# A change to a kernel

A Trainium2 kernel in raw Bass. Each change is traced through the code before it is run; then its result is given, and at the end why.

## The inputs

From the reference program:

~~~python
D_MODEL = 2048
BATCH = 1
SEQ = 256
DEPTH = 2
N_A_LAYERS = DEPTH // 2
N_B_LAYERS = DEPTH - N_A_LAYERS
EPS = 1e-6
MOD_INIT = 0.1
N_MOD = 6
CHUNK = 128
SGU_WIDTH = 2 * D_MODEL
SGU_GROUPS = 16
SGU_GROUP_DIM = SGU_WIDTH // SGU_GROUPS
D_FF = 11 * D_MODEL // 4
CONV_W = 3
N_HEADS = 16
HEAD_DIM = D_MODEL // N_HEADS
N_KV = 4
GROUP = N_HEADS // N_KV
N_BRANCH = 3
N_KV_TENSORS = 2 * N_BRANCH
CMP_LEN = 32
CMP_STRIDE = 16
SLC_LEN = 64
SLC_TOPK = 16
N_FORCED_LOCAL = 2
WINDOW = 512
Q_BLOCK = 128
NEG_INF = -1e30
FORCE_BONUS = 1e4
kernel_name = 'yoco_sgu_nsa_hybrid'
~~~

The reference program's inputs, by name, type and shape:

~~~text
x: float32 [1, 256, 2048]
c: float32 [1, 2048]
mod_w: float32 [2, 2048, 12288]
mod_b: float32 [2, 12288]
norm_gain: float32 [2, 2, 2048]
ffn_w_up: float32 [2, 2048, 11264]
ffn_conv_w: float32 [2, 3, 11264]
ffn_conv_b: float32 [2, 11264]
ffn_w_down: float32 [2, 5632, 2048]
sgu_w_in: float32 [1, 2048, 8192]
sgu_v_gain: float32 [1, 4096]
sgu_w_s: float32 [1, 16, 128, 128]
sgu_b_s: float32 [1, 16, 128]
sgu_w_out: float32 [1, 4096, 2048]
kv_gain: float32 [2048]
kv_mod_w: float32 [2048, 4096]
kv_mod_b: float32 [4096]
w_kv: float32 [2048, 3072]
cmp_pos: float32 [2, 32, 128]
cmp_w1: float32 [2, 4096, 128]
cmp_w2: float32 [2, 128, 128]
k_gain: float32 [3, 128]
nsa_w_in: float32 [1, 2048, 2096]
nsa_q_gain: float32 [1, 128]
nsa_w_o: float32 [1, 2048, 2048]
~~~

## The kernel

This version passes the check below. Parts that the changes do not touch are left out, as marked.

~~~python
from contextlib import ExitStack
import numpy as np
import concourse.bass as bass
from concourse import mybir
P = 128
D = 2048
T = 256
KT = D // P
EPS = 1e-6
SGU_W = 2 * D
SGU_G = 16
D_FF = 11 * D // 4
FT = D_FF // P
NH, NKV, HD = 16, 4, 128
GRP = NH // NKV
CMP_LEN, CMP_STRIDE = 32, 16
NCMP = T // CMP_STRIDE - 1
NB = NKV * NCMP
NGATE = 3 * NH
BIG = 1e30
COLS = 512
TPC = COLS // P
KPP = 4
PIECE = KPP * COLS
SUB = PIECE // 2
# ... lines 26 to 46 left out
PAT = {
    "P0": "sssEsEsEsssE",
    "P2": "sssEsEsEsmssEm",
    "P3": "sssEsEsEsmmssEm",
    "D0": "sssEsEsEsEss",
    "D3": "sssEsEsEsmmEssm",
    "F2": "sssEsEsEsEssmm",
# ... lines 54 to 64 stand in the diff
    return QUARTERS * READY_QUARTER + sum(2 if j in GAIN_OF else 1 for j in range(2, k + 1))
def mod_place(m):
    if m < 2 * KT:
        quarter, r = divmod(m, 2 * KT // QUARTERS)
        return r // TPC, TPC * quarter + r % TPC
    return divmod(m, KT)
class Chunk:
    def __init__(self, kind, loc, pattern, source):
        self.kind, self.loc, self.pattern, self.source = kind, loc, pattern, source
        self.tokens = PAT[pattern]
# ... lines 75 to 88 stand in the diff
    for layer in range(2):
        if layer == 1:
            phases.append(("kv", [Chunk(k, j, p, ("kv", j)) for k, j, p in (
                ("kvf", 0, "F3"), ("kvf", 1, "P3"), ("kvf", 2, "P3"), ("kvt", 3, "P3"), ("kvf", 4, "P3"),
                ("kvt", 5, "P3"))]))
            phases.append(("q", [Chunk("q", 0, "F3", ("q", 0))]))
            phases.append(("cmp", [Chunk("cmp", 0, "P0", ("cmp", 0))]))
            phases.append(("q1", [Chunk("q", 1 + i, "P3", ("q", 0)) for i in range(3)]))
            phases.append(("gate", [Chunk("gate", 0, "G1", ("gate", 0))]))
            add("wo", ["dn"], 4, "P3", ("wo", 0))
        for part, (ups, up_pat, dn_pat) in enumerate(
                ((4, "P2", "P3"), (4, "P2", "P3"), (3, "P2", "Q1")) if layer == 0 else
# ... lines 101 to 107 stand in the diff
    count = dict(c=0, G=0, S=0, M=0, zlo=0, zsum=0, tap2=0, tap1=0, conv=0, gated=0, prod=0, ahi=0, alo=0, xup=0,
                 vread=0, moved=0)
    every, mod_end = [], []
    for name, chunks in phases:
        for ch in chunks:
            ch.in_looped = is_looped(name, chunks)
            ch.n = dict(count)
            ch.piece_of, ch.kinds_of = [], []
            halves = 0
            for tok in ch.tokens:
                if tok == "m" or (tok == "s" and halves % 2 == 0):
                    ch.kinds_of.append("m" if tok == "m" else "w")
                halves += tok == "s"
                if tok != "E":
                    ch.piece_of.append(len(ch.kinds_of) - 1)
# ... lines 123 to 134 left out
            count["c"] += 1
            if k in ("ua", "uv", "u", "kvf", "q", "cmp", "gate"):
                count["zlo"] += 1
                count["zsum"] += 1
            if k in ("ua", "uv"):
                count["tap2"] += 1
                count["tap1"] += 1
                count["conv"] += 1
            if k in ("ua", "u"):
                count["gated"] += 1
            if k in ("uv", "u"):
                count["prod"] += 1
                count["ahi"] += 1
                count["alo"] += 1
            if k == "dn":
# ... lines 150 to 163 stand in the diff
        return "xlow", TPC * (ch.n["xup"] + 1)
    return "zsum", ch.n["zsum"] + 1
class At:
    def __init__(self, first, second=None, it=None, back=0):
        self.first, self.second, self.it, self.back = first, second, it, back
    def val(self, f):
# ... lines 170 to 177 left out
def walk(eng, phases, step):
    prev = None
    for name, chunks in phases:
# ... lines 181 to 183 left out
        for i, ch in enumerate(straight):
# ... lines 185 to 193 left out
PHASES, EVERY, TOTAL, MOD_END = plan()
BY_NAME = dict(PHASES)
ORDER = {ch.n["c"]: ch for ch in EVERY}
def build(nc, io, stop=None):
    phases = PHASES
    if stop is not None:
        names = [n for n, _ in PHASES]
        phases = PHASES[:names.index(stop)]
# ... lines 202 to 204 left out
    with ctx:
# ... lines 206 to 223 left out
        temp = sb("temp", [P, 2, TPC * T])
# ... lines 225 to 231 left out
        vstat = sb("vstat", [P, 24])
        pick = sb("pick", [P, 2 * NH - 1])
        eps = sb("eps", [P, 1])
        banks = ctx.enter_context(nc.psum_tensor("banks", [P, 8, 512], F32))
# ... lines 236 to 251 left out
        def sem(name):
            return ctx.enter_context(nc.semaphore(name))
        raw_loaded = [sem(f"raw_loaded{s}") for s in range(RAW_SLOTS)]
        hi_ready = sem("hi_ready")
        stream = sem("stream")
        sub_done = sem("sub_done")
# ... lines 258 to 284 left out
        h_ready = sem("h_ready")
# ... lines 286 to 289 left out
        conv = sem("conv")
        gated = sem("gated")
        prod = sem("prod")
        ahi = sem("ahi")
        alo = sem("alo")
# ... lines 295 to 300 stand in the diff
        vrstd = sem("vrstd")
        vrec = sem("vrec")
        masked = sem("masked")
        wsn = sem("wsn")
        mixed = sem("mixed")
# ... lines 306 to 341 left out
        read_sems = {"vread": vread, "zsum": zsum, "xlow": xlow}
# ... lines 343 to 346 left out
        H_OF = {"head": (SH1_0, SC1_0, True), "up00": (SH2_0, SC2_0, True), "kv": (SH_KV, SC_KV, True),
                "q": (SH1_1, SC1_1, False), "up10": (SH2_1, SC2_1, True)}
        H_ORDER = [n for n, _ in PHASES if n in H_OF]
        STAT_ORDER = [n for n in H_ORDER if H_OF[n][2]]
        FINISHED = {"sgu_o0": [G1_0], "sgu_o1": [SH2_0], "up00": [SC2_0], "dn00": [G2_0],
                    "up01": [SH_KV], "up02": [SC_KV], "kv": [SH1_1, SC1_1], "wo": [G1_1, SH2_1], "up10": [SC2_1],
# ... lines 353 to 355 left out
        PHASE_OF = {}
        for pname, chunks in PHASES:
            for ch in chunks:
                PHASE_OF[id(ch)] = pname
        X_FROM = {"up00": "sgu_o1", "kv": "dn02", "up10": "wo"}
        def h_index(name):
# ... lines 362 to 367 stand in the diff
            else:
                which, value = free_rule(cur.first)
                step = free_rule(cur.second)[1] - value
                value = value - step * (1 + cur.back) + cur.it * step
            eng.wait_ge(read_sems[which], value)
        def stages_at(name, cur, first, e):
            if cur.first.kind == "vh":
# ... lines 375 to 378 left out
        def done_wait(eng, prev):
            eng.wait_ge(sub_done, prev.val(lambda c: c.n["S"] + c.nsub))
# ... lines 381 to 406 left out
        def attention_act(act):
# ... lines 408 to 412 left out
            act.activation(sq_c, kcmp[:, :], ACT.Square).then_inc(cmp_keys_squared, 1)
# ... lines 414 to 419 left out
            act.wait_ge(zsum, BY_NAME["gate"][0].n["zsum"] + 1)
            act.activation(gates_t, gates_t, ACT.Sigmoid).then_inc(gates_ready, 1)
            for i in range(len(UNITS) + 4):
# ... lines 423 to 434 left out
                if 1 <= i <= len(UNITS):
# ... lines 436 to 438 left out
                    for b, (o, n) in enumerate(((0, NCMP), (16, keys), (16 + T, keys))):
                        part = scores(j)[:, o:o + n]
                        last = act.activation(part, part, ACT.Exp, bias=neg_max[:, 3 * j + b:3 * j + b + 1],
                                              accum_out=denom[:, 3 * j + b:3 * j + b + 1])
                    last.then_inc(exp_ready, 1)
# ... lines 444 to 456 left out
        def attention_dve(dve):
# ... lines 458 to 475 left out
            for b, k in ((1, k_slc), (2, k_win)):
                last = dve.scalar_tensor_tensor(
# ... lines 478 to 480 left out
            last.then_inc(keys_normed, 1)
# ... lines 482 to 490 left out
            for i in range(len(UNITS) + 4):
                if i < len(UNITS):
# ... lines 493 to 500 left out
                    dve.scalar_tensor_tensor(out=short, in0=dist[:, 0:NCMP], scalar=-slopes[h], in1=short,
                                             op0=ALU.mult, op1=ALU.add).then_inc(scores_biased, 1)
# ... lines 503 to 534 left out
        def attention_pool(pool):
            for j in range(len(UNITS)):
                keys = P * (UNITS[j][1] + 1)
                pool.wait_ge(coef_ready, j + 1)
                for b, (o, n) in enumerate(((0, NCMP), (16, keys), (16 + T, keys))):
                    part = scores(j)[:, o:o + n]
                    last = pool.tensor_scalar(part, part, coef[:, 3 * j + b:3 * j + b + 1], None, ALU.mult)
                last.then_inc(weights_scaled, 1)
        def attention_pe(pe):
# ... lines 544 to 547 left out
            for g in range(NKV):
                last = pe.matmul(banks[0:NCMP, 6, HD * g:HD * (g + 1)],
                                 cmp_g[:, NB + NCMP * g:NB + NCMP * (g + 1)], small[:, C_W2 + HD:C_W2 + 2 * HD],
                                 start=True, stop=True, skip_group_check=True)
            last.then_inc(cmp_done, 1)
            pe.wait_ge(keys_squared, 1)
            for r in range(2 * NKV):
                last = pe.matmul(banks[0:16, 7, 0:T], pick[:, NH - 1 - r:2 * NH - 1 - r],
                                 squares[:, 4096 + T * r:4096 + T * (r + 1)], start=(r == 0),
                                 stop=(r == 2 * NKV - 1))
            last.then_inc(square_sums, 1)
            pe.wait_ge(cmp_keys_squared, 1)
            pe.matmul(banks[:, 5, 0:NB], ones[:, :], sq_c, start=True, stop=True).then_inc(square_sums, 1)
            pe.wait_ge(zsum, BY_NAME["q1"][-1].n["zsum"] + 1)
            for h in range(NH):
                if h % TPC == 0:
                    pe.wait_ge(queries_squared, h // TPC + 1)
                last = pe.matmul(banks[0:16, 1, 0:T], pick[:, NH - 1 - h:2 * NH - 1 - h],
                                 squares[:, T * h:T * (h + 1)], start=(h == 0), stop=(h == NH - 1))
            last.then_inc(square_sums, 1)
            pe.wait_ge(rms_inverted, 2)
            pe.wait_ge(zsum, BY_NAME["gate"][0].n["zsum"] + 1)
            for r in range(2 * NKV):
                last = pe.matmul(banks[:, 4 + r // 2, T * (r % 2):T * (r % 2 + 1)],
                                 ident[0:16, r:r + 1].to_broadcast([16, P]), r_k, start=True, stop=True,
                                 skip_group_check=True)
            last.then_inc(key_rms_spread, 1)
            pe.wait_ge(rms_inverted, 3)
            for qb in range(2):
                last = pe.transpose(banks[:, 2, 16 * qb:16 * (qb + 1)], r_q[:, P * qb:P * (qb + 1)],
                                    ident[0:16, 0:16])
            last.then_inc(query_rms_turned, 1)
            pe.wait_ge(gates_ready, 1)
            pe.wait_ge(keys_normed, 2)
            for qb in range(2):
                last = pe.transpose(banks[:, 7, NGATE * qb:NGATE * (qb + 1)], gates_t[:, P * qb:P * (qb + 1)],
                                    ident[0:NGATE, 0:NGATE])
            last.then_inc(gates_turned, 1)
# ... lines 586 to 632 left out
        def z_view(prev):
            kind = prev.first.kind
            if kind in ("ua", "uv"):
# ... lines 636 to 638 left out
            if kind == "q":
                o = TPC * T * prev.first.loc
                return q_raw[:, o:o + TPC * T].rearrange("p (j t) -> p j t", j=TPC)
            dst = {0: kc0, 1: vc0, 2: k_slc, 4: k_win}[prev.first.loc]
            return dst.rearrange("p (j t) -> p j t", j=4)
        def local(prev):
            phase = BY_NAME[PHASE_OF[id(prev.first)]]
            c0 = 0 if prev.first.kind == "v" else phase[0].n["c"]
            per = 2 if prev.first.kind in ("ua", "uv") else 1
            return prev.val(lambda c: (c.n["c"] - c0) // per)
        def act_tiles(prev):
# ... lines 650 to 655 stand in the diff
            name = PHASE_OF[id(prev.first)]
            layer, part = int(name[2]), int(name[3])
            k = local(prev)
            base = (C_CONVB + layer * 2 * FT) if tap is None else C_CONVW + (layer * 3 + tap) * 2 * FT
            base += (FT if prev.first.kind == "uv" else 0) + 16 * part + j
            return small[:, base + 4 * k:base + 4 * k + 1] if isinstance(k, int) else \
# ... lines 662 to 665 left out
        def mix_weights(dve):
            dve.wait_ge(vsq, 16)
            dve.tensor_reduce(vstat[:, 16:18], vstat[:, 0:16].rearrange("p (n c) -> p n c", n=2), AX.X, ALU.add) \
                .then_inc(vred, 1)
            dve.wait_ge(vred, 1)
            dve.tensor_scalar(vstat[:, 20:22], vstat[:, 16:18], 1.0 / SGU_W, EPS, ALU.mult, ALU.add) \
# ... lines 672 to 674 left out
            dve.reciprocal(vstat[:, 22:24], vstat[:, 18:20]).then_inc(vrec, 1)
            dve.wait_ge(vrec, 1)
            dve.wait_ge(masked, 1)
            for n in range(2):
                dve.tensor_scalar(w_sn[:, n, :, :], w_sT, vstat[:, 22 + n:23 + n], None, ALU.mult).then_inc(wsn, 1)
        def mix_tiles(dve, g):
            dve.wait_ge(mix_loaded, 32)
            for ct in range(SGU_W // P):
                dve.wait_ge(mixed, ct + 1)
                dve.scalar_tensor_tensor(
# ... lines 685 to 687 left out
                    op0=ALU.mult, op1=ALU.add).then_inc(sv_ready, 1)
        block = ctx.enter_context(nc.Block())
        @block.sync
        def _(sp):
            def first_pieces(slots):
                for s in slots:
                    sp.dma_start(raw[:, s, :], io["stream"][s * P:(s + 1) * P, :]).then_inc(raw_loaded[s], 16)
# ... lines 695 to 700 left out
            with sp.Fori(1, full) as i:
                for s in range(RAW_SLOTS):
                    sp.wait_ge(stream, i * (2 * RAW_SLOTS) + (2 * (s + 1) - 2 * RAW_SLOTS))
                    sp.dma_start(raw[:, s, :], io["stream"][bass.ds(i * (RAW_SLOTS * P) + s * P, P), :]) \
                        .then_inc(raw_loaded[s], 16)
            for g in range(full * RAW_SLOTS, n_pieces):
                sp.wait_ge(stream, 2 * (g - RAW_SLOTS + 1))
                sp.dma_start(raw[:, g % RAW_SLOTS, :], io["stream"][g * P:(g + 1) * P, :]) \
                    .then_inc(raw_loaded[g % RAW_SLOTS], 16)
            last = phases[-1][1]
# ... lines 711 to 717 left out
        def _(act):
# ... lines 719 to 722 left out
            for q in range(QUARTERS):
                if q >= 2:
                    act.wait_ge(x_squares_read, q - 1)
                act.activation(temp[:, q % 2, :], x[:, TPC * q:TPC * (q + 1), :].rearrange("p k t -> p (k t)"),
                               ACT.Square).then_inc(x_squared, 1)
# ... lines 728 to 731 left out
            def split_hi(cur, u, tok):
                off, chunk = cur.first.piece_of[tok], cur.first
                slot = cur.static(lambda c: (c.n["G"] + off) % RAW_SLOTS)
                out = cur.static(lambda c: (c.n["S"] + u) % SPLIT_SLOTS)
                act.wait_ge(raw_loaded[slot], cur.val(lambda c: 16 * ((c.n["G"] + off) // RAW_SLOTS + 1)))
                if cur.second is not None or chunk.n["S"] + u >= SPLIT_SLOTS:
                    act.wait_ge(sub_done, cur.val(lambda c: c.n["S"] + u - SPLIT_SLOTS + 1))
# ... lines 739 to 744 stand in the diff
                    k = STAT_ORDER.index(name)
                    act.wait_ge(xhalf, 3 * k)
                    for j in range(TPC):
                        act.wait_ge(xlow, TPC * BY_NAME[X_FROM[name]][3].n["xup"] + j + 1)
                        act.activation(y4[:, j, :], x[:, 3 * TPC + j, :], ACT.Square).then_inc(squared, 1)
                    act.wait_ge(summed, k + 1)
# ... lines 751 to 755 left out
                for kt in tiles:
                    act.wait_ge(normed, KT * i + kt + 1)
                    act.activation(h_op[:, kt, 0:T], temp8[:, kt % 8, :], ACT.Identity, bias=vec(shift, kt)) \
                        .then_inc(h_hi, 1)
            def evacuate(e, name, cur, prev, first):
                kind = prev.first.kind
                g = group(prev)
                if e == 0 and kind in ("ua", "uv", "u", "kvf", "q", "cmp", "gate"):
                    done_wait(act, prev)
# ... lines 765 to 777 left out
                    act.activation(out, src, ACT.Copy).then_inc(zlo, 1)
# ... lines 779 to 789 left out
                if e == 1 and kind == "u":
                    act.wait_ge(zsum, prev.val(lambda c: c.n["zsum"] + 1))
                    act.activation(gt, y, ACT.Gelu_apprx_tanh).then_inc(gated, 1)
                if e == 3 and kind in ("uv", "u"):
                    act.wait_ge(prod, prev.val(lambda c: c.n["prod"] + 1))
                    act.activation(act_tiles(prev)[:, :, 0:T], y4, ACT.Copy).then_inc(ahi, 1)
                if e == 1 and kind == "cmp":
                    act.wait_ge(zsum, prev.val(lambda c: c.n["zsum"] + 1))
                    act.activation(cmp_g[:, :], cmp_g[:, :], ACT.Gelu_apprx_tanh).then_inc(cmp_gelu, 1)
                if e == 2 and kind == "cmp":
                    act.activation(squares[:, 4096:6144], scratch[:, 4096:6144], ACT.Square).then_inc(keys_squared, 1)
                done_q = 0 if kind == "cmp" else prev.first.loc if kind == "q" and prev.first.loc else None
                if e == 2 and done_q is not None:
                    act.wait_ge(zsum, prev.first.n["zsum"] + 1)
# ... lines 804 to 827 stand in the diff
                    act.activation(dst.rearrange("p (n c) -> p n c", n=2), banks[:, g:g + 2, :], ACT.Copy) \
                        .then_inc(vread, 1)
                if e == 3 and name == "kv" and not first and cur.first.loc in (3, 4):
                    i = cur.first.loc - 3
                    act.wait_ge(blk, i + 1)
                    act.activation(blk_view(i)[:, :, 0:NB], blocks.rearrange("p (l n) -> p l n", l=CMP_LEN),
                                   ACT.Copy).then_inc(blk_hi, 1)
                if e == 3 and first and name == "sgu_u0":
                    act.wait_ge(vmean, 1)
                    act.activation(vstat[:, 18:20], vstat[:, 20:22], ACT.Sqrt).then_inc(vrstd, 1)
                if e == 3 and first and name == "wo":
# ... lines 839 to 850 stand in the diff
                            quarter = cur.first.loc
                            make_h(name, range(TPC * quarter, TPC * (quarter + 1)), first,
                                   READY_QUARTER * (quarter + 1))
                        for stage in stages_at(name, cur, first, e):
                            evacuate(stage, name, cur, prev, first)
                        if first and name in H_OF and name != "head":
                            make_h(name, h_tiles(e), H_OF[name][2] and e == 0, ready_after(H_OF[name][1]))
                        e += 1
            walk(act, phases, step)
        @block.vector
        def _(dve):
# ... lines 862 to 867 left out
            def split_lo(cur, u, tok):
# ... lines 869 to 873 left out
                half = (u % 2) * SUB
                dve.tensor_tensor(w_lo[:, out, 0:n], raw[:, slot, half:half + n], w_hi[:, out, 0:n].bitcast(F32),
                                  ALU.subtract).then_inc(stream, 2 if chunk.kind == "gate" else 1)
            def mod_piece(cur, m, tok):
                off = cur.first.piece_of[tok]
                slot = cur.static(lambda c: (c.n["G"] + off) % RAW_SLOTS)
                dve.wait_ge(raw_loaded[slot], cur.val(lambda c: 16 * ((c.n["G"] + off) // RAW_SLOTS + 1)))
                looped = cur.first.in_looped
                slice_, kt = mod_place(cur.first.n["M"] + m)
                column = KT * slice_ + kt
# ... lines 884 to 887 left out
                dve.tensor_tensor_reduce(raw[:, slot, :], raw[:, slot, :], c_all[:, :], 1.0, 0.0, ALU.mult, ALU.add,
                                         out).then_inc(stream, 2)
                of_chunk = cur.first.kinds_of.count("m")
                if m == of_chunk - 1:
                    if looped:
                        dve.wait_ge(stream, cur.val(lambda c: 2 * (c.n["G"] + off + 1)))
                        first_column = cur.val(lambda c: c.n["M"])
# ... lines 895 to 900 stand in the diff
                    if MOD_END[k]["moved"]:
# ... lines 902 to 908 stand in the diff
                    .then_inc(mod_ready, 1)
                if k in GAIN_OF:
                    g = C_GAIN + KT * GAIN_OF[k] + lo
                    dve.wait_ge(mod_ready, ready - 1)
                    dve.scalar_tensor_tensor(out=out, in0=out, scalar=1.0, in1=small[:, g:g + n], op0=ALU.add,
# ... lines 914 to 917 left out
            def make_h(name, tiles, fresh, ready):
                i = h_index(name)
                shift, scale, _ = H_OF[name]
# ... lines 921 to 928 left out
                def norm(kt):
                    if kt >= 8:
                        dve.wait_ge(h_ready, KT * i + kt - 7)
                    elif i:
                        dve.wait_ge(h_ready, KT * i)
                    dve.scalar_tensor_tensor(out=temp8[:, kt % 8, :], in0=x[:, kt, :], scalar=vec(scale, kt),
                                             in1=rstd[:, :], op0=ALU.mult, op1=ALU.mult).then_inc(normed, 1)
                def low(kt):
                    dve.wait_ge(h_hi, KT * i + kt + 1)
                    dve.scalar_tensor_tensor(out=h_op[:, kt, T:HILO], in0=temp8[:, kt % 8, :],
                                             scalar=vec(shift, kt), in1=h_op[:, kt, 0:T].bitcast(F32),
                                             op0=ALU.add, op1=ALU.subtract).then_inc(h_ready, 1)
# ... lines 941 to 946 left out
            def evacuate(e, name, cur, prev, first):
# ... lines 948 to 951 left out
                if e == 0 and kind in ("ua", "uv", "u", "kvf", "q", "cmp", "gate"):
# ... lines 953 to 959 left out
                    dve.tensor_tensor(out, src, out, ALU.add).then_inc(zsum, 1)
                if e == 1 and kind in ("ua", "uv"):
                    dve.wait_ge(zeroed, 1)
                    for j in range(TPC):
                        dve.wait_ge(tap2, prev.val(lambda c: TPC * c.n["tap2"]) + j + 1)
                        dve.scalar_tensor_tensor(
                            out=y4[:, j, :], in0=zpad[:, j, 1:1 + T], scalar=conv_col(prev, 1, j),
                            in1=y4[:, j, :], op0=ALU.mult, op1=ALU.add).then_inc(tap1, 1)
                    for j in range(TPC):
                        dve.wait_ge(tap1, prev.val(lambda c: TPC * c.n["tap1"]) + j + 1)
                        last = dve.scalar_tensor_tensor(
                            out=y4[:, j, :], in0=zpad[:, j, 0:T], scalar=conv_col(prev, 0, j),
                            in1=y4[:, j, :], op0=ALU.mult, op1=ALU.add)
                    last.then_inc(conv, 1)
                whole = first and name in H_OF
                if kind == "dn" and (e == 0 or e == 1 and not whole):
# ... lines 976 to 980 left out
                    for part, j in UPDATES["all" if whole else e]:
# ... lines 982 to 985 left out
                        else:
                            done_wait(dve, prev)
                        kt = TPC * prev.first.loc + j
                        dve.scalar_tensor_tensor(
                            out=x[:, kt, :], in0=banks[:, g + j, T * part:T * (part + 1)], scalar=vec(gate, kt),
                            in1=x[:, kt, :], op0=ALU.mult, op1=ALU.add).then_inc(xlow if part else xup, 1)
                if kind == "uv" and first and e == 2:
# ... lines 993 to 995 left out
                if kind == "uv" and first and e == 3:
# ... lines 997 to 1000 left out
                if e == 3 and first and name == "sgu_u0":
                    mix_weights(dve)
                if e == 3 and first and name == "wo":
                    attention_dve(dve)
            def step(name, cur, prev, first):
                u = m = e = 0
# ... lines 1007 to 1012 stand in the diff
                        m += 1
                        if name == "head" and first and m == 6:
                            invert_rms(0)
                    else:
                        if first and e == 0:
                            for k in FINISHED.get(name, []):
                                mod_vector(k)
                        if name == "head":
                            if first:
                                dve.wait_ge(small_loaded, 16)
                            for k in (SH1_0, SC1_0):
                                mod_vector(k, cur.first.loc)
                            quarter = cur.first.loc
                            make_h(name, range(TPC * quarter, TPC * (quarter + 1)), first,
                                   READY_QUARTER * (quarter + 1))
# ... lines 1028 to 1038 left out
        def _(pool):
# ... lines 1040 to 1043 left out
            def sum_squares(k, q):
# ... lines 1045 to 1048 left out
                pool.wait_ge(xlow, TPC * (BY_NAME[X_FROM[name]][q].n["xup"] + 1))
# ... lines 1050 to 1056 left out
                pool.tensor_tensor(gt[:, 512:1024], y[:, 0:512], y[:, 512:1024], ALU.add).then_inc(xhalf, 1)
                pool.wait_ge(xhalf, n + 1)
                pool.tensor_tensor(gt[:, 256:512], gt[:, 512:768], gt[:, 768:1024], ALU.add).then_inc(xquarter, 1)
# ... lines 1060 to 1062 left out
                else:
                    pool.tensor_tensor(gt[:, 0:256], gt[:, 0:256], gt[:, 256:512], ALU.add).then_inc(xsum, 1)
# ... lines 1065 to 1067 left out
            def step(name, cur, prev, first):
                kind = prev.first.kind if prev else None
                if kind == "u" or kind == "uv" and not first:
# ... lines 1071 to 1074 left out
                    else:
                        half = int(PHASE_OF[id(prev.first)][-1])
# ... lines 1077 to 1088 left out
                if name == "kv" and not first and cur.first.loc in (3, 4):
                    i = cur.first.loc - 3
                    src = (kc0, vc0)[i]
                    pool.wait_ge(zsum, BY_NAME["kv"][i].n["zsum"] + 1)
                    if i:
                        pool.wait_ge(blk_lo, 1)
                    else:
                        pool.wait_ge(h_ready, KT * (h_index("kv") + 1))
                    for g in range(NKV):
                        token = src[:, g * T:(g + 1) * T].rearrange("p (n l) -> p l n", l=CMP_STRIDE)
                        for part in range(2):
                            c0 = C_POS + CMP_LEN * i + CMP_STRIDE * part
                            last = pool.tensor_tensor(
# ... lines 1102 to 1106 left out
                    last.then_inc(blk, 1)
# ... lines 1108 to 1114 left out
        def _(pe):
            def operand_wait(name, u):
# ... lines 1117 to 1120 left out
                if name in H_OF and name != "head":
                    pe.wait_ge(h_ready, KT * h_index(name) + 2 * (u + 1))
# ... lines 1123 to 1128 left out
                elif name.startswith("sgu_o"):
                    pe.wait_ge(alo, BY_NAME["sgu_u" + name[-1]][need - 1].n["alo"] + 1)
# ... lines 1131 to 1136 left out
            for q in range(QUARTERS):
                pe.wait_ge(x_squared, q + 1)
                for j in range(TPC):
                    last = pe.matmul(banks[:, 0, 0:T], ones[:, :], temp[:, q % 2, T * j:T * (j + 1)],
                                     start=(q == 0 and j == 0), stop=(q == QUARTERS - 1 and j == TPC - 1))
                last.then_inc(summed if q == QUARTERS - 1 else x_squares_read, 1)
            def step(name, cur, prev, first):
# ... lines 1144 to 1150 left out
                if first and name in H_OF and H_OF[name][2] and name != "head":
# ... lines 1152 to 1154 left out
                    for j in range(TPC):
                        pe.wait_ge(squared, TPC * (k - 1) + j + 1)
                        last = pe.matmul(banks[:, 0, 0:T], ones[:, :], y[:, T * j:T * (j + 1)], start=False,
                                         stop=(j == TPC - 1))
                    last.then_inc(summed, 1)
                operand = h_op if name in ("head", "sgu_v", "sgu_u0", "sgu_u1", "kv", "q", "q1", "gate") or \
                    name.startswith("up") else act_op
                u = 0
                for tok, t in enumerate(cur.first.tokens):
                    if t != "s":
                        continue
                    off = cur.first.piece_of[tok]
                    slot = cur.static(lambda c: (c.n["S"] + u) % SPLIT_SLOTS)
                    pe.wait_ge(stream, cur.val(lambda c: 2 * (c.n["G"] + off) + u % 2 + 1))
                    if first:
# ... lines 1170 to 1177 stand in the diff
                            for k in range(2):
# ... lines 1179 to 1188 stand in the diff
                        lo = w_lo[:, slot, 0:KT * NGATE].rearrange("p (k c) -> p k c", k=KT)
                        for kt in range(KT):
                            pe.matmul(banks[0:NGATE, g, :], hi[:, kt, :], operand[:, kt, :], start=(kt == 0),
                                      stop=False, skip_group_check=True)
                            last = pe.matmul(banks[0:NGATE, g, 0:T], lo[:, kt, :], operand[:, kt, 0:T],
                                             start=False, stop=(kt == KT - 1), skip_group_check=True)
                    elif kind == "cmp":
                        hi = w_hi[:, slot, :].rearrange("p (l c) -> p l c", l=8)
                        lo = w_lo[:, slot, :].rearrange("p (l c) -> p l c", l=8)
                        i = u // 4
                        for k in range(8):
                            row = 8 * (u % 4) + k
                            rows = blk_view(i)[:, row, :]
                            pe.matmul(banks[:, g + i, 0:2 * NB], hi[:, k, :], rows, start=(row == 0), stop=False,
                                      skip_group_check=True)
                            last = pe.matmul(banks[:, g + i, 0:NB], lo[:, k, :], rows[:, 0:NB], start=False,
                                             stop=(row == CMP_LEN - 1), skip_group_check=True)
                    else:
                        hi = w_hi[:, slot, :].rearrange("p (k c) -> p k c", k=2)
                        lo = w_lo[:, slot, :].rearrange("p (k c) -> p k c", k=2)
                        last_kt = 2 * cur.first.nsub - 1
                        for j in range(TPC):
                            for k in range(2):
                                kt = 2 * u + k
                                pe.matmul(banks[:, g + j, :], hi[:, k, P * j:P * (j + 1)], operand[:, kt, :],
                                          start=(kt == 0), stop=False, skip_group_check=True)
                                last = pe.matmul(banks[:, g + j, 0:T], lo[:, k, P * j:P * (j + 1)],
                                                 operand[:, kt, 0:T], start=False, stop=(kt == last_kt),
                                                 skip_group_check=True)
                            if kind == "dn" and u == cur.first.nsub - 1 and j < TPC - 1:
                                last.then_inc(tile_done, 1)
                    last.then_inc(sub_done, 1)
                    u += 1
            def mix_pe(g):
                pe.wait_ge(vread, 8)
                for ct in range(SGU_W // P):
                    if ct >= 4:
                        pe.wait_ge(sv_ready, ct - 3)
                    for n in range(2):
                        if ct == 0:
                            pe.wait_ge(wsn, n + 1)
                        last = pe.matmul(banks[:, g + ct % 4, P * n:P * (n + 1)], sv[:, ct, P * n:P * (n + 1)],
                                         w_sn[:, n, ct // 2, :], start=True, stop=True, skip_group_check=True)
                    last.then_inc(mixed, 1)
                pe.wait_ge(sv_ready, SGU_W // P)
            walk(pe, phases, step)
def stream_pieces(a):
# ... lines 1236 to 1242 left out
    def weights(ch):
        s, i = ch.source, ch.loc
        if s not in cache:
# ... lines 1246 to 1260 left out
            elif s[0] == "kv":
# ... lines 1262 to 1265 left out
                cache[s] = cut(a["nsa_w_o"][0])
            elif s[0] == "cmp":
                cache[s] = a["cmp_w1"].reshape(2, 2, 16, P, HD).transpose(0, 1, 3, 2, 4).reshape(1, 4, P, PIECE)
            elif s[0] == "gate":
                g = a["nsa_w_in"][0][:, D:].reshape(KT, P, NGATE).transpose(1, 0, 2).reshape(P, KT * NGATE)
                cache[s] = np.zeros((1, 1, P, PIECE), np.float32)
# ... lines 1272 to 1278 stand in the diff
            return w[ch.loc]
        return w[i]
    for _, chunks in PHASES:
        for ch in chunks:
            g, m, q = ch.n["G"], ch.n["M"], 0
            w = weights(ch) if ch.source else None
            for kind in ch.kinds_of:
                if kind == "m":
                    slice_, kt = mod_place(m)
                    name, block = MODS[slice_]
                    o = D * block + P * kt
# ... lines 1290 to 1339 left out
~~~

## The check

Each version is built for the chip and then run in the instruction-level simulator with its race detector on. The run must end, and the outputs must be finite and agree with the reference within bounds. A version can fail by a data race, a semaphore race, a deadlock, NaN or inf, wrong values, a read of memory that it has not written, or a refusal by the build. The simulator fills memory that was never written with NaN and refuses most reads of bytes that still belong to an earlier tile. The race detector takes semaphore waits and drains, with what follows from them, as order. Queue order serves between TensorE's matmuls and transposes, except in the row-tile case below; on another engine it does not order a compute instruction's write after an earlier compute instruction's read, whatever the distance. It also counts as data races, when nothing orders them, two engines on one PSUM bank and 32-partition quadrant, reads included; two matmuls from different row tiles of one tiling mode into one bank and quadrant; and two Pool instructions in which different Q7 cores both read or both write the same 16 partitions, the cores being counted from each operand's start partition. A wait on an engine's compute instruction covers its earlier compute instructions. Most reads of SBUF or PSUM bytes last written under another tensor's name are refused, padding included.

## Change 1, to the kernel above

~~~diff
--- before.py
+++ after.py
@@ -54,11 +54,21 @@
     "F3": "sssEsEsEsEssmmm",
     "Q0": "sssEEsEsEs",
     "Q1": "sssEEsEsEsm",
-    "H0": "mmmmmmmmE" + 4 * "ssmm",
-    "H": "E" + 4 * "ssmm",
-    "H3": "Essssssss",
+    "H0": "mmmmmmmmE" + 4 * "ssm",
+    "H": 4 * "ssm",
+    "HE": "E" + 4 * "ssm",
     "G1": "smmE",
 }
+HALF_SETS = [(0, 0, "H0"), (1, 0, "H"), (1, 1, "HE"), (0, 1, "H"), (0, 2, "HE"), (1, 2, "H"), (1, 3, "HE"),
+             (0, 3, "H")]
+RUN_ENDS = [0, 2, 4, 6, 7]
+RUN_STARTS = [0, 1, 3, 5, 7]
+EVACUATE_V, FINISH_V = {}, {}
+for run, hs in enumerate(RUN_ENDS):
+    for i in range(4):
+        for table_, at in ((EVACUATE_V, 8 * hs + 2 * i + 4), (FINISH_V, 8 * hs + 2 * i + 5)):
+            key = ("head", at // 8, at % 8) if at < 64 else ("sgu_u0", 0, at - 64)
+            table_.setdefault(key, []).append((run, hs, i))
 QUARTERS = 4
 READY_QUARTER = 3
 def ready_after(k):
@@ -75,14 +85,15 @@
         self.nsub = self.tokens.count("s")
         self.n = {}
 def is_looped(name, chunks):
-    return len(chunks) >= 6 and name != "kv"
+    return len(chunks) >= 6 and name not in ("kv", "head")
 def plan():
     phases = []
     def add(name, kinds, count, pattern, source):
         phases.append((name, [Chunk(kinds[i % len(kinds)], i // len(kinds), pattern, source)
                               for i in range(count)]))
-    phases.append(("head", [Chunk("vh", i, p, ("sgu_v", 0)) for i, p in enumerate(("H0", "H", "H", "H3"))]))
-    phases.append(("sgu_v", [Chunk("v", 4 + i, "P3", ("sgu_v", 0)) for i in range(4)]))
+    phases.append(("head", [Chunk("vh", quarter, p, ("sgu_v", 0)) for _, quarter, p in HALF_SETS]))
+    for hs, ch in enumerate(phases[0][1]):
+        ch.hs, ch.half = hs, HALF_SETS[hs][0]
     for half in range(2):
         add(f"sgu_u{half}", ["u"], 4, "P3", ("sgu_u", half))
         add(f"sgu_o{half}", ["dn"], 4, "P3", ("sgu_out", half))
@@ -101,7 +112,8 @@
                 ((4, "P2", "P0"), (4, "P0", "P0"), (3, "P0", "Q0"))):
             add(f"up{layer}{part}", ["ua", "uv"], 2 * ups, up_pat, ("up", layer, part))
             if part == 0:
-                phases[-1][1][0] = Chunk("ua", 0, "F2", ("up", layer, part))
+                phases[-1][1][0] = Chunk("ua", 0, "F3", ("up", layer, part))
+                phases[-1][1][1] = Chunk("uv", 0, "P3", ("up", layer, part))
             add(f"dn{layer}{part}", ["dn"], 4, dn_pat, ("down", layer, part))
             if dn_pat in ("P0", "P3"):
                 phases[-1][1][0] = Chunk("dn", 0, "D" + dn_pat[1], ("down", layer, part))
@@ -150,14 +162,12 @@
                 count["xup"] += 1
             if k in ("v", "kvt"):
                 count["vread"] += 1
-            if k == "vh" and ch.loc == QUARTERS - 1:
-                count["vread"] += 4
+            if k == "vh":
+                count["vread"] += 1
             every.append(ch)
     assert count["M"] == len(MODS) * KT
     return phases, every, count, mod_end
 def free_rule(ch):
-    if ch.kind == "vh":
-        return "vread", {2: 1, 3: 3}[ch.loc]
     if ch.kind in ("v", "kvt"):
         return "vread", ch.n["vread"] + 1
     if ch.kind == "dn":
@@ -295,6 +305,8 @@
         xup = sem("xup")
         xlow = sem("xlow")
         vread = sem("vread")
+        v_copied = sem("v_copied")
+        v_added = sem("v_added")
         vsq = sem("vsq")
         vred = sem("vred")
         vmean = sem("vmean")
@@ -362,6 +374,9 @@
             return H_ORDER.index(name)
         def free_wait(eng, cur):
             if cur.first.kind == "vh":
+                return
+            if PHASE_OF[id(cur.first)] == "sgu_u0" and cur.first.loc < 2:
+                eng.wait_ge(v_added, 10 + 2 * cur.first.loc)
                 return
             if cur.second is None:
                 which, value = free_rule(ORDER[cur.first.n["c"] - 2])
@@ -650,6 +665,8 @@
             k = local(prev)
             return act_op[:, TPC * k:TPC * k + TPC, :] if isinstance(k, int) else \
                 act_op[:, bass.ds(k * TPC, TPC), :]
+        def v_bank(i, n):
+            return banks[:, 2 * i + n, :].rearrange("p (c t) -> p c t", t=P)
         def v_tiles(k, n):
             return sv[:, 4 * k:4 * k + 4, P * n:P * (n + 1)]
         def conv_col(prev, tap, j):
@@ -739,6 +756,30 @@
                 n = KT * NGATE if chunk.kind == "gate" else SUB
                 half = (u % 2) * SUB
                 act.activation(w_hi[:, out, 0:n], raw[:, slot, half:half + n], ACT.Copy).then_inc(hi_ready, 1)
+            def evacuate_v(run, hs, i):
+                k = 4 * BY_NAME["head"][hs].half + i
+                if run < 2:
+                    act.wait_ge(sub_done, 8 * hs + 2 * i + 2)
+                    for n in range(2):
+                        last = act.activation(v_tiles(k, n), v_bank(i, n), ACT.Copy)
+                    last.then_inc(v_copied, 1)
+                if run >= 3:
+                    act.wait_ge(v_added, 4 * (run - 2) + i + 1)
+                    for n in range(2):
+                        last = act.activation(v_tiles(k, n), v_tiles(k, n), ACT.Gelu_apprx_tanh)
+                    last.then_inc(vread, 1)
+            def square_v(run, hs, i):
+                if run < 3:
+                    return
+                k = 4 * BY_NAME["head"][hs].half + i
+                done = 4 * (run - 3) + i
+                act.wait_ge(h_ready, KT)
+                act.wait_ge(vread, done + 1)
+                for n in range(2):
+                    if done:
+                        act.wait_ge(vsq, 2 * done + n - 1)
+                    act.activation(temp[:, n, 0:COLS].rearrange("p (c t) -> p c t", t=P), v_tiles(k, n),
+                                   ACT.Square, accum_out=vstat[:, k + 8 * n:k + 8 * n + 1]).then_inc(vsq, 1)
             def make_h(name, tiles, fresh, ready):
                 i = h_index(name)
                 if fresh and name != "head":
@@ -804,24 +845,6 @@
                     o = TPC * T * done_q
                     act.activation(squares[:, o:o + TPC * T], q_raw[:, o:o + TPC * T], ACT.Square) \
                         .then_inc(queries_squared, 1)
-                v_chunks = [(prev.first.n["c"], g)] if kind == "v" else \
-                    [(k, 2 * k) for k in range(4)] if kind == "vh" and prev.first.loc == QUARTERS - 1 else []
-                if e == 0 and v_chunks:
-                    done_wait(act, prev)
-                    for k, bank in v_chunks:
-                        for n in range(2):
-                            last = act.activation(v_tiles(k, n),
-                                                  banks[:, bank + n, :].rearrange("p (c t) -> p c t", t=P),
-                                                  ACT.Gelu_apprx_tanh)
-                        last.then_inc(vread, 1)
-                if e == 2:
-                    for k, _ in v_chunks:
-                        act.wait_ge(vread, k + 1)
-                        for n in range(2):
-                            if k:
-                                act.wait_ge(vsq, 2 * k + n - 1)
-                            act.activation(temp[:, n, 0:COLS].rearrange("p (c t) -> p c t", t=P), v_tiles(k, n),
-                                           ACT.Square, accum_out=vstat[:, k + 8 * n:k + 8 * n + 1]).then_inc(vsq, 1)
                 if e == 0 and kind == "kvt":
                     done_wait(act, prev)
                     dst = v_slc if prev.first.loc == 3 else v_win
@@ -839,12 +862,18 @@
                     attention_act(act)
             def step(name, cur, prev, first):
                 u, e = 0, 0
-                if first and name == "sgu_v":
+                if name == "head" and cur.first.hs == 5:
                     act.dma_start(w_sT, io["w_s"].rearrange("p (g t) -> p g t", g=SGU_G)).then_inc(mix_loaded, 16)
                     act.dma_start(b_sb, io["b_s"].rearrange("p (g t) -> p g t", g=SGU_G)).then_inc(mix_loaded, 16)
                 for tok, t in enumerate(cur.first.tokens):
                     if t == "s":
                         split_hi(cur, u, tok)
+                        if name in ("head", "sgu_u0"):
+                            hs = cur.first.hs if name == "head" else cur.first.loc
+                            for what in FINISH_V.get((name, hs, u), []):
+                                square_v(*what)
+                            for what in EVACUATE_V.get((name, hs, u), []):
+                                evacuate_v(*what)
                         u += 1
                     elif t == "E":
                         if name == "head":
@@ -895,6 +924,19 @@
                         dst = mod_sums[:, first_column:first_column + of_chunk] if isinstance(first_column, int) \
                             else mod_sums[:, bass.ds(first_column, of_chunk)]
                         dve.tensor_copy(dst, mod_col[:, 0:of_chunk]).then_inc(mod_moved, 1)
+            def add_v(run, hs, i):
+                if run < 2:
+                    return
+                half = BY_NAME["head"][hs].half
+                dve.wait_ge(sub_done, 8 * hs + 2 * i + 2)
+                if run == 4:
+                    dve.wait_ge(v_added, i + 1)
+                else:
+                    dve.wait_ge(v_copied, 4 * half + i + 1)
+                for n in range(2):
+                    part = v_tiles(4 * half + i, n)
+                    last = dve.tensor_tensor(part, v_bank(i, n), part, ALU.add)
+                last.then_inc(v_added, 1)
             def mod_vector(k, quarter=None):
                 if quarter is None:
                     dve.wait_ge(stream, 2 * (MOD_END[k]["piece"] + 1))
@@ -902,7 +944,7 @@
                         dve.wait_ge(mod_moved, MOD_END[k]["moved"])
                     lo, n, ready = 0, KT, ready_after(k)
                 else:
-                    dve.wait_ge(stream, 2 * (BY_NAME["head"][quarter].n["G"] + (0 if quarter else 2 * TPC)))
+                    dve.wait_ge(stream, 2 * (BY_NAME["head"][2 * quarter].n["G"] + (0 if quarter else 2 * TPC)))
                     lo, n, ready = TPC * quarter, TPC, READY_QUARTER * (quarter + 1)
                 out = modv[:, k, lo:lo + n]
                 dve.tensor_tensor(out, out, small[:, C_MODB + KT * k + lo:C_MODB + KT * k + lo + n], ALU.add) \
@@ -1007,6 +1049,10 @@
                 for tok, t in enumerate(cur.first.tokens):
                     if t == "s":
                         split_lo(cur, u, tok)
+                        if name in ("head", "sgu_u0"):
+                            hs = cur.first.hs if name == "head" else cur.first.loc
+                            for what in EVACUATE_V.get((name, hs, u), []):
+                                add_v(*what)
                         u += 1
                     elif t == "m":
                         mod_piece(cur, m, tok)
@@ -1170,8 +1216,18 @@
                         operand_wait(name, u)
                     if kind in ("v", "kvt", "vh"):
                         pair, g = (u, g) if kind != "vh" else (2 * cur.first.loc + u % 2, 2 * (u // 2))
-                        if kind == "vh" and u < 2:
-                            pe.wait_ge(h_ready, 2 * (pair + 1))
+                        fresh_k, last_k = 0, KT - 1
+                        if kind == "vh":
+                            run = [r for r in range(5) if RUN_STARTS[r] <= cur.first.hs][-1]
+                            fresh_k = 4 * BY_NAME["head"][RUN_STARTS[run]].loc
+                            last_k = 4 * BY_NAME["head"][RUN_ENDS[run]].loc + 3
+                            if u < 2:
+                                pe.wait_ge(h_ready, 2 * (pair + 1))
+                            if run and cur.first.hs == RUN_STARTS[run] and u % 2 == 0:
+                                if run <= 2:
+                                    pe.wait_ge(v_copied, 4 * (run - 1) + u // 2 + 1)
+                                else:
+                                    pe.wait_ge(v_added, 4 * (run - 3) + u // 2 + 1)
                         hi = w_hi[:, slot, :].rearrange("p (k c) -> p k c", k=2)
                         lo = w_lo[:, slot, :].rearrange("p (k c) -> p k c", k=2)
                         for n in range(2):
@@ -1179,10 +1235,10 @@
                                 kt = 2 * pair + k
                                 a_hi, a_lo = (operand[:, kt, o + P * n:o + P * (n + 1)] for o in (0, T))
                                 out = banks[:, g + n, :]
-                                pe.matmul(out, a_hi, hi[:, k, :], start=(kt == 0), stop=False,
+                                pe.matmul(out, a_hi, hi[:, k, :], start=(kt == fresh_k), stop=False,
                                           skip_group_check=True)
                                 pe.matmul(out, a_hi, lo[:, k, :], start=False, stop=False, skip_group_check=True)
-                                last = pe.matmul(out, a_lo, hi[:, k, :], start=False, stop=(kt == KT - 1),
+                                last = pe.matmul(out, a_lo, hi[:, k, :], start=False, stop=(kt == last_k),
                                                  skip_group_check=True)
                     elif kind == "gate":
                         hi = w_hi[:, slot, 0:KT * NGATE].rearrange("p (k c) -> p k c", k=KT)
@@ -1272,7 +1328,7 @@
                 cache[s][0, 0, :, :KT * NGATE] = g
         w = cache[s]
         if ch.kind == "vh":
-            return w[0:4, i]
+            return w[4 * ch.half:4 * ch.half + 4, i]
         if ch.kind in ("ua", "uv"):
             return w[i, 0 if ch.kind == "ua" else 1]
         if ch.kind in ("kvf", "kvt"):
~~~

### Trace

1. The hunks in order.
- PAT: head patterns become H0 (8+4 `m`), H and HE (4 `m` each). HALF_SETS, RUN_ENDS, RUN_STARTS and the EVACUATE_V/FINISH_V tables are new.
- plan: head becomes 8 unlooped `vh` chunks and `sgu_v` goes. `up{layer}0` chunk 0 goes F2→F3 and chunk 1 becomes P3. `vread` rises once per `vh`.
- Semaphores `v_copied` and `v_added` are added; `free_wait` gets a `sgu_u0` case; `v_bank` is new.
- ScalarE: `evacuate_v` and `square_v` replace the old blocks on sv, temp, vstat, vread and vsq. The mix DMAs move to hs 5.
- VectorE: `add_v` on PSUM and sv; the `mod_vector` quarter wait is re-indexed.
- PE: start/stop tiles per run and bank-reuse waits. The host weight slice is by half.

2. Do the runs cover K once? Run 0 is hs0 (half 0, q0); run 1 is hs1-2 (half 1, q0, q1); run 2 is hs3-4 (half 0, q1, q2); run 3 is hs5-6 (half 1, q2, q3); run 4 is hs7 (half 0, q3). `fresh_k` is 0, 0, 4, 8, 12 and `last_k` is 3, 7, 11, 15, 15. Each half sums kt 0..15 once, and each run's first matmul in a bank has start set. The Trainium skill's PSUM page says such a first matmul clears the whole bank's bits in the written quadrants. Each group owns its bank `2*(u//2)+n`, so no other open group is hurt.

3. Bank reuse. Run 1 waits `v_copied >= i+1`, run 2 `>= 4+i+1`, run 3 `v_added >= i+1`, run 4 `>= 4+i+1`. The copies of run 0 give 1..4 and of run 1 give 5..8; the adds of runs 2, 3 and 4 give 1..4, 5..8 and 9..12. `sgu_u0` chunk 0 has c=8; taking its banks as 0-3, it needs i=0 and 1 of run 4, so 10, and chunk 1 needs 12. `10 + 2 * cur.first.loc` gives both.

4. Is any head wait circular? Evacuation places are 8*hs+2i+4: run 0 at 4, 6, 8, 10 and run 4 at 60, 62, 64, 66. At place 4, ScalarE waits `sub_done >= 2`, which needs only halves 0 and 1, already split by both engines. hs1 u=0 needs `v_copied` 1, from place 4. At `sgu_u0` chunk 0, PE needs `v_added` 10, made at place 62, inside hs7. All advance.

5. sv order. `add_v` of run 2 waits `v_copied` i+1, of run 3 `4+i+1`, and run 4 waits `v_added` i+1, its own earlier write. The Gelu waits `v_added` 4+i+1 or 8+i+1. `square_v` waits `vread >= done+1`, and its temp slot waits `vsq >= 2*done+n-1`, exactly the previous square in that slot. `vsq` reaches 16 and `vread` 8, as `mix_weights` and `mix_pe` want. One PSUM input per VectorE add is legal. The dtype of sv is in lines left out.

6. Modulation for the head quarters. `m` tokens done before the E of hs0, 2, 4, 6: 8, 12+4=16, 24, 32. Quarter q needs 8(q+1): 8, 16, 24, 32. The wait `2 * G` of chunk `2*quarter` covers the pieces before that chunk. This holds.

7. Modulation afterwards: the `m` count fell early and was made up later. Does every `mod_vector` still follow its pieces on the VectorE queue? Old totals at phase ends: head 32, `sgu_v` 44, four sgu phases 92, up00 108, dn00 120, up01 136, dn01 148, up02 160, dn02 164, kv 182, q 185, q1 194, gate 196, wo 208, up10 224. New: head 40, sgu 88, up00 18→106, dn00 118, up01 134, dn01 146, up02 158, dn02 162, kv 180, q 183, q1 192, gate 194, wo 206, up10 18→224. Both end at 224 = 14 × 16, so the assertion in `plan` is met.

8. Each vector fills 16 pieces. The order follows from FINISHED and from `ready_after(k)`, which counts `mod_ready` cumulatively in k: SH1_0 and SC1_0 are 0 and 1, then G1_0 2, SH2_0 3, SC2_0 4, G2_0 5, SH_KV 6, SC_KV 7, SH1_1 8, SC1_1 9, G1_1 10, SH2_1 11, SC2_1 12. Needed counts against new phase-start counts:
- sgu_o0: 48 against 52.
- sgu_o1: 64 against 76.
- up00: 80 against 88.
- dn00: 96 against 106.
- up01: 112 against 118.
- up02: 128 against 146.
- kv: 160 against 162.
- wo: 192 against 194.
- up10 (`[SC2_1]`): 208 against 206.

The old count at up10 was exactly 208.

9. Could the two missing pieces come before the use? up10's first chunk is now F3, `sssEsEsEsEssmmm`: all three `m` follow every E. At the first E, `if first and e == 0` runs `mod_vector(SC2_1)`, whose first line is `dve.wait_ge(stream, 2 * (MOD_END[k]["piece"] + 1))`. The finishing piece is m=207, the second `m` of that same chunk. Its `stream` increment is `dve.tensor_tensor_reduce(...).then_inc(stream, 2)`, issued on VectorE after this wait. Every printed `stream` increment is VectorE's (`split_lo` and `mod_piece`). VectorE therefore waits for its own later instruction, and no other engine can release it. PE then stops at up10's `squared`, and the sync engine at `stream`.

10. Is the index of SC2_1 safe to use? The MODS list and the filling of MOD_END are left out. But the passing counts meet 208 exactly at up10, dn02's 164 covers 160, gate's 196 covers 192, and 14 vectors fill 224. Only G2_1 is left for the last 16, so slot 12 for SC2_1 fits every printed figure.

11. Remaining places. up phases are looped, so three `m` per chunk now use `mod_col[:, 0:of_chunk]` with of_chunk 3; the width of `mod_col` is left out, and no verdict is drawn from it. The host slice `w[4*half:4*half+4, i]` feeds four column blocks for quarter i, matching `v_tiles(4*half+i)`. The mix DMAs at hs 5 precede `mix_tiles`.

12. Weighing: the head's new copies, adds and bank reuse close on `v_copied` and `v_added`. The one followed fault is the `stream` wait at up10's first E, two pieces short, which holds on every schedule. The forecast is a deadlock, with the unseen MODS order as the main doubt.

Verdict before the run: it deadlocks (chance of passing: 12 in 100).

### Result

The version deadlocked.

~~~text
DeadlockException: Deadlock detected!
simulate(): machine quiescent with 25 timeline(s) still parked — deadlock:
  Core 0: DVE waits for an instruction of its own.
  The program has branches, so an instruction said to be still to come may never run.
  Core 0: DVE is stuck at I-8310 (EventSemaphore, just before kernel.py:950): stream (Sem105) is 993 and must be >= 1002. DVE I-8369 (TensorTensor, kernel.py:904) would add 1, but comes 30 instructions after this wait, on the same engine; 190 more instructions would add to it.
  Core 0: 
~~~

## Trying a fix

Steps 8 and 9 found this fault. Phase `up10` starts at piece 495 (`stream` 990), three splits give 993, and m=207 is piece 500, hence 1002. Two `m` must move before `up10`; `cmp` with `P2` holds them, keeping its splits and E places.

~~~diff
--- before.py
+++ after.py
@@ -104,5 +104,5 @@
                 ("kvt", 5, "P3"))]))
             phases.append(("q", [Chunk("q", 0, "F3", ("q", 0))]))
-            phases.append(("cmp", [Chunk("cmp", 0, "P0", ("cmp", 0))]))
+            phases.append(("cmp", [Chunk("cmp", 0, "P2", ("cmp", 0))]))
             phases.append(("q1", [Chunk("q", 1 + i, "P3", ("q", 0)) for i in range(3)]))
             phases.append(("gate", [Chunk("gate", 0, "G1", ("gate", 0))]))
@@ -113,6 +113,6 @@
             add(f"up{layer}{part}", ["ua", "uv"], 2 * ups, up_pat, ("up", layer, part))
             if part == 0:
-                phases[-1][1][0] = Chunk("ua", 0, "F3", ("up", layer, part))
-                phases[-1][1][1] = Chunk("uv", 0, "P3", ("up", layer, part))
+                phases[-1][1][0] = Chunk("ua", 0, "F2" if layer else "F3", ("up", layer, part))
+                phases[-1][1][1] = Chunk("uv", 0, "P2" if layer else "P3", ("up", layer, part))
             add(f"dn{layer}{part}", ["dn"], 4, dn_pat, ("down", layer, part))
             if dn_pat in ("P0", "P3"):
~~~

The `m` totals become 182 after `cmp`, wait-free through `q1`, and with 9, 2 and 12 more they meet 208 before `up10`; its F2 and seven P2 chunks end at 224. Every split keeps its order relative to the E places. The risks are the unseen width of `mod_col` for the three `m` in looped `up00`, and a race or wrong value that the deadlock hid. The counts are firm, so a pass is likely. Chance of passing: 80 in 100.

The patched version passed the check.

The run confirms in the simulator, not on a chip, that with 208 `m` pieces before `up10` every wait ends. The patch cures the order and adds no wait. It gives up the larger patterns in `up10`; `cmp` takes their two pieces. By the counts a layer 0 `up` phase could carry them too (not run). The forecast's "The `m` totals become 182 after `cmp`" is false: they are 183 after `q` and 185 after `cmp`.

## Why change 1 failed

Where the engine that waits for pieces is also the only one that issues their increments, the wait can end only if all the pieces it counts precede it there. The rule comes from the code and the message. Before the change the count at `up10` met the need with nothing to spare; the change left it two short. A chip would hang too (not run): the Trainium skill's TensorE page calls VectorE's queue strict FIFO, and its page on hangs lists unsatisfiable semaphore waits.

The trace in hindsight. Steps 7 to 9 decided it, and their phase totals, needs and piece number hold on a recount.

Step 10 inferred the place of SC2_1 from the counts, with MODS left out; the message bears it out. Step 11's doubt about `mod_col` with three `m` is settled as far as the simulator goes: the patched version keeps "F3" and "P3" in the looped `up00`. That step's "three `m` per chunk" is too wide: only the first two chunks of `up00` and of `up10` have three, and the other six keep two. Step 3 assumed banks 0-3 for `sgu_u0` chunk 0 and step 5 left sv's dtype open; the patched version keeps both as they were and passes.

To carry over. When streamed work is moved between phases, compare the running total before each wait with what that wait needs, counting also the pieces of its own phase that come before it. An equal grand total does not help if the last pieces now follow, on one engine's queue, the wait that needs them.
